# A change to a kernel

A Trainium2 kernel in Tile. Each change is traced through the code before it is run; then its result is given, and at the end why.

## The inputs

From the reference program:

~~~python
D_MODEL = 1024
BATCH = 1
SEQ = 1024
DEPTH = 1
DEC_BATCH = 8
DEC_SEQ = 1
PAST_LEN = 8192
PAGE_SIZE = 128
A_HEADS = 4
A_DK = 128
A_DV = 128
A_KWIDTH = A_HEADS * A_DK
A_WIDTH = A_HEADS * A_DV
CONV_WIDTH = 4
CONV_CH = 2 * A_KWIDTH + A_WIDTH
DELTA_CHUNK = 64
B_GROUPS = 4
B_WIDTH = D_MODEL // 2
B_CHUNK = 128
MEM_LEN = 256
C_HEADS = 4
C_DH = 128
C_WIDTH = C_HEADS * C_DH
N_BRANCH = 3
EPS = 1e-6
SPLIT_SIZES = (A_KWIDTH, A_KWIDTH, A_WIDTH, A_HEADS, A_HEADS, A_WIDTH,
               B_WIDTH, B_WIDTH, B_WIDTH, C_WIDTH, C_WIDTH, N_BRANCH * D_MODEL)
IN_COLS = sum(SPLIT_SIZES)
kernel_name = "hybrid_delta_chunkmlp_memxattn_step"
_first_inputs = setup_inputs
_narrow_inputs = setup_inputs
~~~

The reference program's inputs, by name, type and shape:

~~~text
x_prompt: float32 [1, 1024, 1024]
x_sample: float32 [8, 1, 1024]
cache_mem_k: float32 [1, 8, 256, 4, 128]
cache_mem_v: float32 [1, 8, 256, 4, 128]
state_delta: float32 [1, 8, 4, 128, 128]
state_conv: float32 [1, 8, 3, 1536]
mem_prompt: float32 [1, 256, 1024]
norm_g: float32 [1, 1024]
w_in: float32 [1, 1024, 7688]
conv_w: float32 [1, 4, 1536]
a_log: float32 [1, 4]
dt_bias: float32 [1, 4]
a_norm_g: float32 [1, 128]
ln_v_g: float32 [1, 512]
ln_v_b: float32 [1, 512]
w_spatial: float32 [1, 4, 128, 128]
b_spatial: float32 [1, 4, 128]
mem_norm_g: float32 [1, 1024]
w_mem_kv: float32 [1, 1024, 1024]
w_br_a: float32 [1, 512, 1024]
w_br_b: float32 [1, 512, 1024]
w_br_c: float32 [1, 512, 1024]
b_gate: float32 [1, 3, 1024]
w_out: float32 [1, 1024, 1024]
final_norm_g: float32 [1024]
~~~

## The kernel

This version passes the check below. Parts that the changes do not touch are left out, as marked.

~~~python
from contextlib import ExitStack
import numpy as np
import concourse.bass as bass
import concourse.bacc as bacc
import concourse.tile as tile
from concourse import mybir
from concourse._compat import with_exitstack
from concourse.bass_utils import run_bass_kernel_spmd
from concourse.masks import make_identity
F32 = mybir.dt.float32
F32R = mybir.dt.float32r
I32 = mybir.dt.int32
AF = mybir.ActivationFunctionType
ALU = mybir.AluOpType
AX = mybir.AxisListType
PSUM = bass.MemoryType.PSUM
DRAM = bass.MemoryType.DRAM
P = 128
D = 1024
T = 1024
NB = 8
NT = T + NB
KT = D // P
NW = 344
NS = 3
H = 4
CC = 8
MEM = 256
EPS = 1e-6
DKS = 128 ** -0.5
NEG = -1.0e30
PARTS = [slice(0, 256), slice(256, 512), slice(512, 768), slice(768, NT)]
O_Q, O_K, O_V, O_AB, O_AG = 0, 512, 1024, 1536, 1544
O_BU, O_BV, O_BG, O_CQ, O_CG, O_MG = 2056, 2568, 3080, 3592, 4104, 4616
_INS = [
# ... lines 36 to 59 left out
_OUTS = [
# ... lines 61 to 70 left out
def lay_in(inputs):
    a = {n: np.asarray(v) for n, v in inputs.items()}
    def by_part(v):
        return v.reshape(-1, P).T
    out = dict(a)
    x = np.concatenate([a["x_prompt"].reshape(T, D), a["x_sample"].reshape(NB, D)])
    x = x.T.reshape(KT, P, NT).transpose(1, 0, 2)
    out["x_t"] = np.concatenate([x[:, :, s].reshape(P, -1) for s in PARTS], axis=1)
    w = a["w_in"].reshape(D, 7688)
    def tiles(w):
        return w.reshape(-1, P, w.shape[1] // P, P).transpose(2, 1, 0, 3).reshape(w.shape[1] // P, P, -1)
    kv = a["w_mem_kv"].reshape(D, D)
    v = kv[:, 512:].reshape(4, 2, P, 512).transpose(0, 2, 1, 3).reshape(4, P, -1)
    out["w_tiles"] = np.concatenate([tiles(w[:, :O_AB]), tiles(w[:, O_AG:]), tiles(kv[:, :512]), v])
    out["w_ab"] = w[:, O_AB:O_AG].reshape(KT, P, 8).transpose(1, 0, 2)
    out["w_br"] = np.stack([tiles(a[n].reshape(512, D)) for n in ("w_br_a", "w_br_b", "w_br_c")])
    out["mem_t"] = a["mem_prompt"].reshape(MEM, D).T.reshape(KT, P, MEM).transpose(1, 0, 2)
    out["cols"] = np.concatenate(
        [by_part(a[n]) for n in ("norm_g", "mem_norm_g", "b_gate", "conv_w", "a_norm_g")], axis=1
    )
    out["conv_old"] = a["state_conv"].reshape(24, 12, P).transpose(2, 1, 0)
    out["w_spatial_t"] = a["w_spatial"].reshape(H, P, P).transpose(2, 0, 1)
    return {n: np.ascontiguousarray(out[n].reshape(shape)) for n, shape in _INS}
def lay_out(r):
    new = r["conv_new"].T
    return (
# ... lines 97 to 102 left out
        r["sd_sample"].reshape(1, NB, H, P, P),
        np.concatenate([r["conv_kept"], new[3:, None]], axis=1).reshape(1, NB, 3, 1536),
        r["cv_sample"].reshape(1, NB, 1, 512),
    )
class Streams:
    def __init__(self):
        self.items = []
    def add(self, gen):
        self.items.append([gen, 0])
    def tick(self):
        for it in list(self.items):
            if it[1] > 0:
                it[1] -= 1
                continue
            try:
                it[1] = next(it[0]) or 0
            except StopIteration:
                self.items.remove(it)
    def until(self, cond):
        while not cond():
            assert self.items
            self.tick()
@with_exitstack
def tile_mixer_step(ctx: ExitStack, tc: tile.TileContext, a):
    nc = tc.nc
    V, S, G, PE, SP = nc.vector, nc.scalar, nc.gpsimd, nc.tensor, nc.sync
    ctx.enter_context(tc.manual_schedule())
    run = Streams()
    tick = run.tick
    done = set()
    def pool(name, bufs=1, **kw):
        return tc.tile_pool(name=name, bufs=bufs, **kw)
    def scoped(st, name, bufs=1, side="left"):
        return st.enter_context(pool(name, bufs, side=side, reuse_waits="tile"))
    const = ctx.enter_context(pool("const"))
    hst = ExitStack()
    big = scoped(hst, "big", side="right")
    wp = ctx.enter_context(pool("wp", 2))
    sm = ctx.enter_context(pool("sm", 2))
    dr = ctx.enter_context(pool("dr", 1, space=DRAM))
    ps = ctx.enter_context(pool("ps", 1, space=PSUM))
    def pj():
        return ps.tile([P, 512], F32, tag="pj", name="pj", bufs=2)
    def tp():
        return ps.tile([P, 512], F32, tag="tp", name="tp", bufs=2)
    def dl():
        return ps.tile([P, 512], F32, tag="dl", name="dl", bufs=4)
    def f32(ap):
        return ap.bitcast(F32)
    def split(hi, lo, src):
        S.copy(out=hi, in_=src)
        V.tensor_tensor(out=lo, in0=src, in1=f32(hi), op=ALU.subtract)
    def rsqrt_ops(out, x, tag):
        t = sm.tile([P, x.shape[1]], F32, tag=tag + "_t", name="rs_t")[: x.shape[0]]
        yield V.tensor_scalar(
            out=out.bitcast(I32), in0=x.bitcast(I32), scalar1=-0.5,
            scalar2=float(0x5F3759DF), op0=ALU.mult, op1=ALU.add,
        )
        for _ in range(3):
            yield V.tensor_tensor(out=t, in0=out, in1=out, op=ALU.mult)
            yield V.scalar_tensor_tensor(out=t, in0=t, scalar=0.5, in1=x, op0=ALU.mult, op1=ALU.mult)
            yield V.scalar_tensor_tensor(
                out=out, in0=t, scalar=1.5, in1=out, op0=ALU.subtract, op1=ALU.mult, reverse0=True
            )
    def rsqrt(out, x, tag):
        for _ in rsqrt_ops(out, x, tag):
            pass
    def rsqrt_slow(out, x, tag, per=4):
        for i, _ in enumerate(rsqrt_ops(out, x, tag)):
            if i % per == per - 1:
                yield
    ident = const.tile([P, P], F32, name="ident")
    make_identity(nc, ident)
    ones = const.tile([P, P], F32, name="ones")
    G.memset(ones, 1.0)
    colv = const.tile([P, 89], F32, name="colv")
    c_mn, c_bg, c_cw, c_an = 8, 16, 40, 88
    hTh = big.tile([P, KT, NT], F32R, name="hTh")
    hTl = big.tile([P, KT, NT], F32R, name="hTl")
    def transpose(out, in_):
        p = in_.shape[0]
        PE.transpose(out, in_, ident[:p, :p])
    gate_col = [(br, f) for br in (0, 2, 1) for f in range(KT)]
    n_gate = [1]
    def gates(n):
        n_gate[0] += n
        return [("gate", i) for i in range(n_gate[0] - n, n_gate[0])]
# ... lines 190 to 205 left out
    def w_of(kind, i):
        if kind == "br":
            br, f = gate_col[i]
            return a["w_br"][br, f], H
        if kind == "gate":
            br, f = gate_col[i]
            return a["w_tiles"][36 + br * KT + f], KT
        return a["w_tiles"][tile0[kind] + i], KT
    order = [(k, i) + w_of(k, i) for k, i in sum(plan_a, []) + plan_c + plan_m]
    raws, splits, w_pos = {}, {}, [0]
    def w_load(i, eng=None):
        if i < len(order) and i not in raws:
            nk = order[i][3]
            raws[i] = wp.tile([P, KT, P], F32, tag="raw", name="raw", bufs=4)[:, :nk]
            (eng or S).dma_start(out=raws[i].rearrange("p k n -> p (k n)"), in_=order[i][2])
    def w_split(i, slow=True, eng=V, pool=wp):
        if i < len(order) and i not in splits:
            nk = order[i][3]
            hi = pool.tile([P, KT, P], F32R, tag="whi", name="whi")[:, :nk]
            lo = pool.tile([P, KT, P], F32R, tag="wlo", name="wlo")[:, :nk]
            splits[i] = (hi, lo)
            S.copy(out=hi, in_=raws[i])
            if slow:
                yield
            eng.tensor_tensor(out=lo, in0=raws[i], in1=f32(hi), op=ALU.subtract)
    def w_next(*key, now=False):
        i = w_pos[0]
        w_pos[0] += 1
        assert order[i][:2] == key
        w_load(i + 2)
        w_load(i + 3)
        for _ in w_split(i, slow=False):
            pass
        def ahead():
            if not now:
                yield
            yield from w_split(i + 1)
        run.add(ahead())
        return splits.pop(i)
    def mm3(out, wh, wl, rh, rl, nk, ticks=True):
        ops = [(w(k), r(k)) for w, r in ((wh, rh), (wh, rl), (wl, rh)) for k in range(nk)]
        for i, (w, r) in enumerate(ops):
            PE.matmul(out, lhsT=w, rhs=r, start=(i == 0), stop=(i == len(ops) - 1))
            if ticks and i % 6 == 5:
                tick()
    def h_group(w, n, sl=None):
        sl = sl or slice(n * NW, (n + 1) * NW)
        o = pj()[:, :sl.stop - sl.start]
        mm3(o, lambda k: w[0][:, k], lambda k: w[1][:, k], lambda k: hTh[:, k, sl], lambda k: hTl[:, k, sl], KT)
        return sl, o
    def project(kind, i, evac):
        w = w_next(kind, i)
        for n in range(NS):
            evac(n, *h_group(w, n))
    def spread(np_, rs, tiles):
        t = dl()
        at = 0
        for i, n in tiles:
            dg = np_.tile([P, P], F32, tag="dg", name="dg", bufs=2)[:n, :n]
            V.tensor_scalar(out=dg, in0=ident[:n, :n], scalar1=rs[:n, i:i + 1], scalar2=None, op0=ALU.mult)
            PE.matmul(t[:, at:at + n], lhsT=ones[:n], rhs=dg, start=True, stop=True)
            at += n
        return t[:, :at]
    def scale(x, r, col, k):
        V.scalar_tensor_tensor(
            out=x[:, k], in0=x[:, k], scalar=colv[:, col + k:col + k + 1], in1=r, op0=ALU.mult, op1=ALU.mult
        )
    def mem_norm(np_, srcs, dst_h, dst_l):
        ss = np_.tile([P, 2], F32, tag="nss", name="mss")
        r = np_.tile([P, 2], F32, tag="nrs", name="mrs")
        xt = np_.tile([P, KT, MEM], F32, name="memT", bufs=1)
        xs = []
        for i, src in enumerate(srcs):
            x = np_.tile([P, D], F32, tag="x", name="x")
            SP.dma_start(out=x, in_=src)
            xs.append(x)
        SP.dma_start(out=xt, in_=a["mem_t"])
        yield 6
        for i, x in enumerate(xs):
            S.activation(out=x, in_=x, func=AF.Square, accum_out=ss[:, i:i + 1])
            yield 1
        V.tensor_scalar(out=ss, in0=ss, scalar1=1.0 / D, scalar2=EPS, op0=ALU.mult, op1=ALU.add)
        yield from rsqrt_slow(r, ss, "m", 2)
        t = spread(np_, r, [(0, P), (1, P)])
        yield 1
        for b in range(2):
            ks = slice(b * 4, b * 4 + 4)
            for k in range(b * 4, b * 4 + 4):
                scale(xt, t, c_mn, k)
                if k % 2:
                    yield
            split(dst_h[:, ks], dst_l[:, ks], xt[:, ks])
            yield 1
        done.add("mem")
    warm = const.tile([P, 1], F32, name="warm")
    S.activation(out=warm, in_=ones[:, 0:1], func=AF.Silu)
    nst = ExitStack()
    np_ = scoped(nst, "norm", side="right")
    srcs = [a["x_prompt"][i * P:(i + 1) * P] for i in range(CC)] + [a["x_sample"]]
    rows = [P] * CC + [NB]
    part = PARTS
    in_part = [(0, 1), (2, 3), (4, 5), (6, 7, 8)]
    xT = [np_.tile([P, KT, s.stop - s.start], F32, name=f"xT{n}") for n, s in enumerate(part)]
    xin = {}
    def x_load(*tiles):
        for i in tiles:
            x = xin[i] = np_.tile([P, D], F32, tag="x", name="x", bufs=5)
            SP.dma_start(out=x[:rows[i]], in_=srcs[i])
    def xt_load(n):
        SP.dma_start(
            out=xT[n].rearrange("p k n -> p (k n)"), in_=a["x_t"][:, KT * part[n].start:KT * part[n].stop]
        )
    x_load(0, 1)
    xt_load(0)
    SP.dma_start(out=colv, in_=a["cols"])
    w_load(0, SP)
    x_load(2, 3)
    w_load(1, SP)
    xt_load(1)
    w_load(2, SP)
    x_load(4)
    nss = np_.tile([P, 9], F32, name="nss")
    nrs = np_.tile([P, 9], F32, name="nrs")
    V.memset(nss, 1.0)
    xst = ExitStack()
    xp = scoped(xst, "xp")
    scT = xp.tile([P, 12, 24], F32, name="scT")
    wab = xp.tile([P, KT, 8], F32, name="wab")
    wab2 = xp.tile([P, KT, 16], F32R, name="wab2")
    def n_square(i):
        x = xin[i][:rows[i]]
        S.activation(out=x, in_=x, func=AF.Square, accum_out=nss[:rows[i], i:i + 1])
    def n_newton(n):
        sl = slice(in_part[n][0], in_part[n][-1] + 1)
        x = nss[:, sl]
        V.tensor_scalar(out=x, in0=x, scalar1=1.0 / D, scalar2=EPS, op0=ALU.mult, op1=ALU.add)
        yield from rsqrt_ops(nrs[:, sl], x, f"n{n}")
    def n_split(n, b, eng=V):
        ks = slice(b * 4, b * 4 + 4)
        x, hi, lo = xT[n][:, ks], hTh[:, ks, part[n]], hTl[:, ks, part[n]]
        S.copy(out=hi, in_=x)
        eng.tensor_tensor(out=lo, in0=x, in1=f32(hi), op=ALU.subtract)
    def n_part(n):
        x = xT[n]
        r = spread(np_, nrs, [(i, rows[i]) for i in in_part[n]])
        yield
        for k in range(KT):
            scale(x, r, 0, k)
            if k % 2:
                yield
        n_split(n, 0)
        n_split(n, 1)
        done.add(("norm", n))
    n_square(0)
    n_square(1)
    for _ in n_newton(0):
        pass
    wsp = [w_split(0, eng=G), w_split(1, eng=G)]
    next(wsp[0])
    for _ in n_part(0):
        pass
    next(wsp[0], None)
    next(wsp[1])
    n_square(2)
    n_square(3)
    next(wsp[1], None)
    for _ in w_split(2, slow=False, eng=G, pool=np_):
        pass
    xt_load(2)
    x_load(5, 6)
    xt_load(3)
    x_load(7, 8)
    w_load(3)
    SP.dma_start(out=wab, in_=a["w_ab"])
    SP.dma_start(out=scT, in_=a["conv_old"])
    SP.dma_start(out=a["conv_kept"], in_=a["state_conv"][:, 1:3, :])
    def norm_gen():
        for n in range(1, 4):
            yield
            for i, _ in enumerate(n_newton(n)):
                if i % 4 == 3:
                    yield
            yield from n_part(n)
            if n < 3:
                for i in in_part[n + 1]:
                    n_square(i)
        split(wab2[:, :, 0:8], wab2[:, :, 8:16], wab)
    run.add(norm_gen())
    ya_d, bv_d, ug_d, yc_d, yb_d = (
        [dr.tile([P, NT], F32, name=f"{n}{h}") for h in range(H)] for n in ("ya", "bv", "ug", "yc", "yb")
    )
    gate_d = {}
    def stage():
        return wp.tile([P, NT], F32, tag="stg", name="stg", bufs=3)
    def bc4(x):
        return x.unsqueeze(2).to_broadcast([P, x.shape[1], P])
    dst = ExitStack()
    kq_t, v_t, kq_s = {}, {}, {}
    xraw = {}
    def conv_gen(ti, dstk, raw, key):
        SP.dma_start(out=a["conv_new"][ti * P:(ti + 1) * P], in_=raw[:, T:T + 3 + NB])
        cw = [colv[:, c_cw + j * 12 + ti:c_cw + j * 12 + ti + 1] for j in range(4)]
        d = dstk[:, :T]
        s = scT[:, ti].rearrange("p (b j) -> p j b", j=3)
        e = dstk[:, T:NT]
        if key[0] == "q":
            tmp = xp.tile([P, T], F32, tag="cvt", name="cvt", bufs=1)
            for j in range(4):
                for c in range(0, T, 512):
                    cs = slice(c, c + 512)
                    x = raw[:, j + c:j + c + 512]
                    o = tmp[:, cs] if j else d[:, cs]
                    G.tensor_tensor(out=o, in0=x, in1=cw[j].to_broadcast([P, 512]), op=ALU.mult)
                    if j:
                        G.tensor_tensor(out=d[:, cs], in0=d[:, cs], in1=o, op=ALU.add)
        else:
            V.tensor_scalar(out=d, in0=raw[:, 0:T], scalar1=cw[0], scalar2=None, op0=ALU.mult)
        V.tensor_scalar(out=e, in0=s[:, 0], scalar1=cw[0], scalar2=None, op0=ALU.mult)
        yield
        for j in range(1, 4):
            if key[0] != "q":
                V.scalar_tensor_tensor(out=d, in0=raw[:, j:j + T], scalar=cw[j], in1=d, op0=ALU.mult, op1=ALU.add)
            x = s[:, j] if j < 3 else raw[:, 3 + T:3 + NT]
            V.scalar_tensor_tensor(out=e, in0=x, scalar=cw[j], in1=e, op0=ALU.mult, op1=ALU.add)
            yield 1
        yield 10 if key[0] == "q" else 2
        S.activation(out=dstk, in_=dstk, func=AF.Silu)
        done.add(key)
    def qkv_tile(name, h):
        if name == "k":
            kq_t[h] = xp.tile([P, 2, NT], F32, tag="kq", name="kq")
            v_t[h] = xp.tile([P, NT], F32, tag="vt", name="vt")
        ti, dstk = {
            "k": (4 + h, kq_t[h][:, 0]),
            "v": (8 + h, v_t[h]),
            "q": (h, kq_t[h][:, 1]),
        }[name]
        raw = xp.tile([P, 3 + NT], F32, tag="xraw", name="xraw", bufs=2)
        G.memset(raw[:, 0:3], 0.0)
        def evac(n, sl, o):
            S.copy(out=raw[:, 3 + sl.start:3 + sl.stop], in_=o)
            if n == NS - 1:
                run.add(conv_gen(ti, dstk, raw, (name, h)))
        return evac
    bv0 = stage()
    evacs = [
        qkv_tile("k", 0), qkv_tile("v", 0), lambda n, sl, o: S.copy(out=bv0[:, sl], in_=o),
    ]
    w_pos[0] = 3
    w3 = [splits.pop(i) for i in range(3)]
    for n in range(4):
        run.until(lambda: ("norm", n) in done)
        for i, (w, ev) in enumerate(zip(w3, evacs)):
            ev(NS - 1 if n == 3 else 0, *h_group(w, n, part[n]))
            if n == 3 and i == 0:
                w_load(4)
            if n == 3 and i == 1:
                for _ in w_split(3, slow=False):
                    pass
    SP.dma_start(out=bv_d[0], in_=bv0)
    run.until(lambda: not any(g for g in run.items if g[0].__name__ == "norm_gen"))
    nst.close()
    project("q", 0, qkv_tile("q", 0))
    dp = scoped(dst, "dp")
    mask = dp.tile([P, P], F32, name="mask")
    G.memset(mask, 0.0)
    G.affine_select(
        out=mask, in_=mask, pattern=[[1, P]], compare_op=ALU.is_ge, fill=NEG, base=0, channel_multiplier=-1
    )
    ut = dp.tile([P, P], F32, name="ut")
    G.affine_select(
        out=ut, in_=ones, pattern=[[1, P]], compare_op=ALU.is_ge, fill=0.0, base=0, channel_multiplier=-1
    )
    al_bc = dp.tile([P, 2, H], F32, name="al_bc")
    SP.dma_start(out=al_bc[:, 0], in_=a["a_log"].partition_broadcast(P))
    SP.dma_start(out=al_bc[:, 1], in_=a["dt_bias"].partition_broadcast(P))
    U = dp.tile([P, CC, P], F32, name="U")
    G.memset(U, 0.0)
    TA = dp.tile([64, CC, 64], F32, name="TA")
    G.memset(TA, 0.0)
    ab = dp.tile([16, 9 * P], F32, tag="r", name="ab")
    G.memset(ab[:, NT:], 0.0)
    beta = dp.tile([P, H, 9], F32, name="beta")
    g = dp.tile([P, H, 9], F32, name="g")
    gc = dp.tile([P, H, CC], F32, name="gc")
    eg = dp.tile([P, H, CC], F32, name="eg")
    egl = dp.tile([P, H, CC], F32, name="egl")
    ekd = dp.tile([P, H, CC], F32, name="ekd")
    gcd = dr.tile([32, P], F32, name="gcd")
    bs = dp.tile([P, H, NB], F32, name="bs")
    as_ = dp.tile([P, H, NB], F32, name="as_")
    for n in range(NS):
        sl = slice(n * NW, (n + 1) * NW)
        o = pj()[:16, :NW]
        for k in range(KT):
            PE.matmul(o, lhsT=wab2[:, k], rhs=hTh[:, k, sl], start=(k == 0), stop=False)
            PE.matmul(o, lhsT=wab2[:, k], rhs=hTl[:, k, sl], start=False, stop=(k == KT - 1))
            if k % 3 == 2:
                tick()
        S.copy(out=ab[:, sl], in_=o)
    def gates_gen():
        sel = dp.tile([16, 8], F32, name="sel")
        V.tensor_tensor(out=sel, in0=ident[:16, 0:8], in1=ident[:16, 8:16], op=ALU.add)
        yield
        t = tp()
        for i in range(9):
            PE.matmul(t[:, i * 8:(i + 1) * 8], lhsT=ab[:, i * P:(i + 1) * P], rhs=sel, start=True, stop=True)
        abt = dp.tile([P, 2, H, 9], F32, name="abt")
        V.tensor_copy(out=abt, in_=t[:, :72].rearrange("p (i t h) -> p t h i", i=9, t=2))
        yield
        S.activation(out=beta, in_=abt[:, 0], func=AF.Exp, scale=-1.0)
        z = abt[:, 1]
        V.tensor_tensor(out=z, in0=z, in1=al_bc[:, 1].unsqueeze(2).to_broadcast([P, H, 9]), op=ALU.add)
        e1 = dp.tile([P, H, 9], F32, name="e1")
        V.tensor_scalar(out=e1, in0=z, scalar1=-1.0, scalar2=None, op0=ALU.mult)
        V.tensor_tensor(out=e1, in0=z, in1=e1, op=ALU.min)
        S.activation(out=e1, in_=e1, func=AF.Exp)
        S.activation(out=al_bc[:, 0], in_=al_bc[:, 0], func=AF.Exp)
        yield
        V.tensor_scalar(out=beta, in0=beta, scalar1=1.0, scalar2=None, op0=ALU.add)
        V.reciprocal(out=beta, in_=beta)
        s1 = dp.tile([P, H, 9], F32, name="s1")
        V.tensor_scalar(out=s1, in0=e1, scalar1=2.0, scalar2=None, op0=ALU.add)
        V.reciprocal(out=s1, in_=s1)
        V.tensor_tensor(out=s1, in0=s1, in1=e1, op=ALU.mult)
        s2 = dp.tile([P, H, 9], F32, name="s2")
        V.tensor_tensor(out=s2, in0=s1, in1=s1, op=ALU.mult)
        V.tensor_scalar(out=e1, in0=s2, scalar1=2.0 / 17.0, scalar2=None, op0=ALU.mult)
        yield
        for m in range(15, 1, -2):
# ... lines 536 to 538 left out
        V.scalar_tensor_tensor(out=e1, in0=e1, scalar=2.0, in1=s1, op0=ALU.add, op1=ALU.mult)
        V.scalar_tensor_tensor(out=z, in0=z, scalar=0.0, in1=e1, op0=ALU.max, op1=ALU.add)
# ... lines 541 to 543 left out
        gp = dp.tile([P, H, CC], F32, name="gp")
        V.tensor_copy(out=gp, in_=g[:, :, :CC])
        gpf = gp.rearrange("p h c -> p (h c)")
        yield 3
        t = tp()
        PE.matmul(t[:, 0:32], lhsT=ut, rhs=gpf, start=True, stop=True)
        PE.matmul(t[:, 32:64], lhsT=ones, rhs=gpf, start=True, stop=True)
        PE.matmul(t[:32, 128:256], lhsT=gpf, rhs=ut, start=True, stop=True)
        gcr = dp.tile([32, P], F32, name="gcr")
        S.copy(out=gcr, in_=t[:32, 128:256])
        SP.dma_start(out=gcd, in_=gcr)
        sbg = dr.tile([NB, 2, H], F32, name="sbg")
        SP.dma_start(out=sbg[:, 0], in_=beta[:NB, :, 8])
        SP.dma_start(out=sbg[:, 1], in_=g[:NB, :, 8])
        tg = t[:, 32:64].rearrange("p (h c) -> p h c", h=H)
        V.tensor_copy(out=gc, in_=t[:, 0:32].rearrange("p (h c) -> p h c", h=H))
        V.tensor_tensor(out=ekd, in0=tg, in1=gc, op=ALU.subtract)
        S.activation(out=egl, in_=tg, func=AF.Exp)
        S.activation(out=eg, in_=gc, func=AF.Exp)
        S.activation(out=ekd, in_=ekd, func=AF.Exp)
        sbb = dp.tile([P, NB, 2, H], F32, name="sbb")
        SP.dma_start(out=sbb, in_=sbg.rearrange("b t h -> (b t h)").partition_broadcast(P))
        done.add("gates")
        yield 5
        V.tensor_copy(out=bs, in_=sbb[:, :, 0].rearrange("p b h -> p h b"))
        S.activation(out=as_, in_=sbb[:, :, 1].rearrange("p b h -> p h b"), func=AF.Exp)
        done.add("sgates")
    ag_t = {}
    def sample_gen(h):
        kq, vs = kq_s[h]
        ks, qs = kq[:, 0], kq[:, 1]
        st = dp.tile([P, NB, P], F32, tag="st", name="st")
        SP.dma_start(out=st, in_=a["state_delta"][:, h].rearrange("b k v -> k b v"))
        pr = sm.tile([P, 3, NB], F32, tag="pr", name="pr")
        V.tensor_tensor(out=pr[:, 0], in0=ks, in1=ks, op=ALU.mult)
        V.tensor_tensor(out=pr[:, 1], in0=qs, in1=qs, op=ALU.mult)
        V.tensor_tensor(out=pr[:, 2], in0=ks, in1=qs, op=ALU.mult)
        yield 1
        t = tp()
        PE.matmul(t[:, 0:24], lhsT=ones, rhs=pr.rearrange("p t b -> p (t b)"), start=True, stop=True)
        ssn = sm.tile([P, 24], F32, tag="ssn", name="ssn")
        V.tensor_scalar(out=ssn, in0=t[:, 0:24], scalar1=EPS, scalar2=None, op0=ALU.add)
        kqd = sm.tile([P, NB], F32, tag="kqd", name="kqd")
        V.tensor_copy(out=kqd, in_=t[:, 16:24])
        yield
        rn = sm.tile([P, 16], F32, tag="rn", name="rn")
        yield from rsqrt_slow(rn, ssn[:, 0:16], "ds")
        V.tensor_scalar(out=rn[:, 8:16], in0=rn[:, 8:16], scalar1=DKS, scalar2=None, op0=ALU.mult)
        kqn = sm.tile([P, 2, NB], F32, tag="kqn", name="kqn")
        V.tensor_tensor(out=kqn, in0=kq, in1=rn.rearrange("p (t b) -> p t b", t=2), op=ALU.mult)
        V.tensor_tensor(out=kqd, in0=kqd, in1=rn[:, 0:8], op=ALU.mult)
        V.tensor_tensor(out=kqd, in0=kqd, in1=rn[:, 8:16], op=ALU.mult)
        yield 1
        while "sgates" not in done:
            yield
        r = tp()[:, 0:16].rearrange("p (b t) -> p t b", t=2)
        for b in range(NB):
            PE.matmul(r[:, :, b], lhsT=st[:, b], rhs=kqn[:, :, b], start=True, stop=True)
        d = sm.tile([P, NB], F32, tag="dd", name="dd")
        V.tensor_tensor(out=d, in0=r[:, 0], in1=as_[:, h], op=ALU.mult)
        o = sm.tile([P, NB], F32, tag="do", name="do")
        V.tensor_tensor(out=o, in0=r[:, 1], in1=as_[:, h], op=ALU.mult)
        V.tensor_tensor(out=d, in0=vs, in1=d, op=ALU.subtract)
        V.tensor_tensor(out=d, in0=d, in1=bs[:, h], op=ALU.mult)
        yield
        V.tensor_tensor(out=kqd, in0=kqd, in1=d, op=ALU.mult)
        V.tensor_tensor(out=o, in0=o, in1=kqd, op=ALU.add)
        o2 = sm.tile([P, NB], F32, tag="do2", name="do2")
        V.tensor_tensor(out=o2, in0=o, in1=o, op=ALU.mult)
        yield 1
        t = tp()
        PE.matmul(t[:, 0:8], lhsT=ones, rhs=o2, start=True, stop=True)
        transpose(t[:NB, P:2 * P], d)
        drow = dp.tile([NB, P], F32, tag="drow", name="drow", bufs=2)
        S.copy(out=drow, in_=t[:NB, P:2 * P])
        V.tensor_scalar(out=o2, in0=t[:, 0:8], scalar1=1.0 / P, scalar2=EPS, op0=ALU.mult, op1=ALU.add)
        dd = dr.tile([NB, P], F32, tag="ddr", name="ddr", bufs=4)
        SP.dma_start(out=dd, in_=drow)
        dbc = dp.tile([P, NB, P], F32, tag="dbc", name="dbc")
        SP.dma_start(out=dbc, in_=dd.rearrange("b v -> (b v)").partition_broadcast(P))
        ro = sm.tile([P, NB], F32, tag="dro", name="dro")
        yield
        yield from rsqrt_slow(ro, o2, "do")
        V.tensor_tensor(out=o, in0=o, in1=ro, op=ALU.mult)
        yield
        V.tensor_tensor(out=st, in0=st, in1=bc4(as_[:, h]), op=ALU.mult)
# ... lines 630 to 636 left out
        SP.dma_start(out=a["sd_sample"][:, h].rearrange("b k v -> k b v"), in_=st)
        while ("ag", h) not in done:
            yield
        V.scalar_tensor_tensor(
            out=ag_t[h][:, T:NT], in0=o, scalar=colv[:, c_an:c_an + 1], in1=ag_t[h][:, T:NT], op0=ALU.mult, op1=ALU.mult
        )
        done.add(("sample", h))
    def junk():
        return dp.tile([P, P], F32, tag="junk", name="junk", bufs=2)
    def delta_gen(h):
        while not {("k", h), ("v", h), ("q", h), "gates"} <= done:
            yield
        yield 1
        kq, vt = kq_t[h], v_t[h]
        kqs = sm.tile([P, 2, NB], F32, tag="kqs", name="kqs")
        G.tensor_copy(out=kqs, in_=kq[:, :, T:NT])
        vss = sm.tile([P, NB], F32, tag="vss", name="vss")
        G.tensor_copy(out=vss, in_=vt[:, T:NT])
        kq_s[h] = (kqs, vss)
        gcb = dp.tile([P, CC, P], F32, tag="gcb", name="gcb")
        SP.dma_start(out=gcb, in_=gcd[h * CC:(h + 1) * CC].rearrange("c i -> (c i)").partition_broadcast(P))
        E = dp.tile([P, CC, P], F32, tag="E", name="E")
        ss = sm.tile([P, 2, CC], F32, tag="ss", name="ss")
        Kg = dp.tile([P, CC, P], F32, tag="Kg", name="Kg")
        kd = dp.tile([P, CC, P], F32, tag="kd", name="kd")
        r = dp.tile([P, CC, P], F32, tag="r", name="r")
        ssk = sm.tile([P, CC], F32, tag="ssk", name="ssk")
        cj = sm.tile([P, CC], F32, tag="cj", name="cj")
        ck = sm.tile([P, CC], F32, tag="ck", name="ck")
        nk = sm.tile([P, CC], F32, tag="nk", name="nk")
        halves = [slice(0, 4), slice(4, 8)]
        kt = []
        for cs in halves:
            t = dl().rearrange("p (c n) -> p c n", c=4)
            kt.append(t)
            for c in range(4):
                cc = cs.start + c
                transpose(t[:, c], kq[:, 0, cc * P:(cc + 1) * P])
            for c in range(4):
                cc = cs.start + c
                S.activation(out=junk(), in_=t[:, c], func=AF.Square, accum_out=ss[:, 0, cc:cc + 1])
            V.tensor_tensor(out=Kg[:, cs], in0=t, in1=bc4(eg[:, h, cs]), op=ALU.mult)
            yield 1
        for c in range(CC):
            V.scalar_tensor_tensor(
                out=E[:, c], in0=gcb[:, c], scalar=gc[:, h, c:c + 1], in1=mask, op0=ALU.subtract, op1=ALU.add
            )
            if c % 4 == 3:
                yield
        S.activation(out=E, in_=E, func=AF.Exp)
        S.activation(out=gcb, in_=gcb, func=AF.Exp)
        V.tensor_scalar(out=ssk, in0=ss[:, 0], scalar1=EPS, scalar2=None, op0=ALU.add)
        V.reciprocal(out=cj, in_=ssk)
        V.tensor_tensor(out=cj, in0=cj, in1=beta[:, h, :CC], op=ALU.mult)
        V.tensor_tensor(out=ck, in0=cj, in1=ekd[:, h], op=ALU.mult)
        yield
        LA = dp.tile([P, 2, CC, P], F32, tag="LA", name="LA")
        for c in range(CC):
            t = dl()[:, :256].rearrange("p (t i) -> p t i", t=2)
            sl = slice(c * P, (c + 1) * P)
            PE.matmul(t, lhsT=kq[:, 0, sl], rhs=kq[:, :, sl], start=True, stop=True)
            V.scalar_tensor_tensor(
# ... lines 699 to 701 left out
            if c % 2 == 1:
                yield
        bsl = [slice(32 * b, 32 * b + 32) for b in range(4)]
        b0, b1, b2, b3 = bsl
        ld = dr.tile([CC, 4, 32, 32], F32, tag="ld", name="ld", bufs=2)
        for b in range(4):
            SP.dma_start(out=ld[:, b].rearrange("c j i -> j c i"), in_=LA[bsl[b], 0, :, bsl[b]])
        Lt = dp.tile([P, 32, 32], F32, tag="E", name="Lt")
# ... lines 710 to 712 left out
        X = dp.tile([P, 8, 32], F32, tag="X", name="X")
        G.memset(X, 0.0)
        for q in range(4):
            G.memset(X[bsl[q]].rearrange("p m i -> p (m i)")[:, q:256:36], 1.0)
        for cs, t in zip(halves, kt):
            V.tensor_tensor(out=kd[:, cs], in0=t, in1=bc4(ck[:, cs]), op=ALU.mult)
            yield
        yield from rsqrt_slow(nk, ssk, "nk")
        V.tensor_tensor(out=nk, in0=nk, in1=ssk, op=ALU.mult)
# ... lines 722 to 739 left out
        V.tensor_tensor(out=gcb, in0=qg, in1=gcb, op=ALU.mult)
        yield
        ssq = sm.tile([P, CC], F32, tag="ssq", name="ssq")
        V.tensor_scalar(out=ssq, in0=ss[:, 1], scalar1=EPS, scalar2=None, op0=ALU.add)
        rq = sm.tile([P, CC], F32, tag="rq", name="rq")
        yield from rsqrt_slow(rq, ssq, "rq")
        V.tensor_scalar(out=rq, in0=rq, scalar1=DKS, scalar2=None, op0=ALU.mult)
        yield 2
        for j in range(31):
            m, n = j // 4 + 1, 31 - j
            tm = dp.tile([P, 256], F32, tag="itmp", name="itmp", bufs=2)[:, :m * n].rearrange("p (m n) -> p m n", m=m)
# ... lines 751 to 759 left out
        ud = dr.tile([CC, 4, 8, 4, 32], F32, tag="ud", name="ud", bufs=2)
# ... lines 761 to 766 left out
        T2 = dp.tile([P, CC, 32], F32, tag="T2", name="T2")
        V.transpose(out=TA[b0, :, b0], in_=U[b0, :, b0])
        V.transpose(out=T2[b2], in_=U[b2, :, b2])
        V.transpose(out=TA[b1, :, b1], in_=U[b1, :, b1])
        yield 1
        pn = dp.tile([P, CC, 32], F32, tag="pn", name="pn")
# ... lines 773 to 777 left out
        S.mul(out=pn[b1], in_=t1[b1], mul=-1.0)
        V.tensor_scalar(out=pn[b3], in0=t2[b3], scalar1=-1.0, scalar2=None, op0=ALU.mult)
# ... lines 780 to 786 left out
        V.tensor_copy(out=TA[b1, :, b0], in_=t3[b1, 0])
        S.copy(out=U[b2, :, b3], in_=t4[b2])
        S.copy(out=U[b0, :, b1], in_=t3[b0, 1])
        yield 1
        lo_, hi_ = slice(0, 64), slice(64, 128)
        p2 = dp.tile([P, CC, 64], F32, tag="p2", name="p2")
# ... lines 793 to 795 left out
        S.mul(out=p2[hi_], in_=t1[hi_], mul=-1.0)
# ... lines 797 to 800 left out
        V.tensor_copy(out=U[lo_, :, hi_], in_=t1[lo_])
# ... lines 802 to 810 left out
        sso = sm.tile([P, CC], F32, tag="sso", name="sso")
        Sc = None
        for c in range(CC):
# ... lines 814 to 817 left out
            y = dp.tile([P, P], F32, tag="y", name="y", bufs=2)
# ... lines 819 to 822 left out
            Sn = dp.tile([P, P], F32, tag="S", name="S", bufs=2)
# ... lines 824 to 835 left out
        SP.dma_start(out=a["sd_prompt"][h], in_=Sc)
        ms = sm.tile([P, CC], F32, tag="ms", name="ms")
        V.tensor_tensor(out=ms, in0=rq, in1=rq, op=ALU.mult)
        V.tensor_tensor(out=ms, in0=ms, in1=sso, op=ALU.mult)
        V.tensor_scalar(out=ms, in0=ms, scalar1=1.0 / P, scalar2=EPS, op0=ALU.mult, op1=ALU.add)
        ro = sm.tile([P, CC], F32, tag="ro", name="ro")
        yield from rsqrt_slow(ro, ms, "ro")
        V.tensor_tensor(out=ro, in0=ro, in1=rq, op=ALU.mult)
        V.tensor_tensor(out=o_t, in0=o_t, in1=bc4(ro), op=ALU.mult)
# ... lines 845 to 858 left out
        SP.dma_start(out=ya_d[h], in_=ag_t[h])
        done.add(("delta", h))
    def delta_all():
        yield from gates_gen()
        for h in range(H):
            yield from delta_gen(h)
    def gate_tile(i, t):
        br, f = gate_col[i]
        b = c_bg + br * 8 + f
        project("gate", i, lambda n, sl, o: S.copy(out=t[:, sl], in_=o))
        return dict(out=t, in_=t, func=AF.Sigmoid, bias=colv[:, b:b + 1])
    def gate_spill(i, t, act):
        yield 2
        S.activation(**act)
        gate_d[i] = dr.tile([P, NT], F32, name=f"gate{i}")
        SP.dma_start(out=gate_d[i], in_=t)
    ug_t = {}
    def job(kind, i):
        if kind in ("k", "v", "q"):
            project(kind, i, qkv_tile(kind, i))
        elif kind == "ag":
            t = dp.tile([P, NT], F32, tag="agt", name="agt", bufs=2)
# ... lines 881 to 905 left out
    kTh = kvp.tile([P, H, MEM], F32R, name="kTh")
    kTl = kvp.tile([P, H, MEM], F32R, name="kTl")
    vh = kvp.tile([P, 2, H, P], F32R, name="vh")
    vl = kvp.tile([P, 2, H, P], F32R, name="vl")
    kst = ExitStack()
    mnp = scoped(kst, "memkv", 2, side="right")
    memTh = mnp.tile([P, KT, MEM], F32R, name="memTh", bufs=1)
    memTl = mnp.tile([P, KT, MEM], F32R, name="memTl", bufs=1)
# ... lines 914 to 916 left out
    wsT = bp.tile([P, H, P], F32, name="wsT")
    SP.dma_start(out=wsT, in_=a["w_spatial_t"])
    ws00 = bp.tile([NB, 2, H], F32, name="ws00")
    SP.dma_start(out=ws00[:, 0], in_=a["w_spatial"][:, 0, 0].partition_broadcast(NB))
    SP.dma_start(out=ws00[:, 1], in_=a["b_spatial"][:, 0].partition_broadcast(NB))
    bsp = bp.tile([P, H, P], F32, name="bsp")
    SP.dma_start(out=bsp, in_=a["b_spatial"].rearrange("g t -> (g t)").partition_broadcast(P))
    ln_bc = bp.tile([P, 2, 512], F32, name="ln_bc")
    SP.dma_start(out=ln_bc[:, 0], in_=a["ln_v_g"].partition_broadcast(P))
    SP.dma_start(out=ln_bc[:, 1], in_=a["ln_v_b"].partition_broadcast(P))
# ... lines 927 to 931 left out
    def b_gen():
        yield 14
        vn = []
        def b_load(i):
            n = P if i < 8 else NB
            bt = bp.tile([P, H, P], F32, tag="bt", name="bt", bufs=2)[:, :, :n]
            for g_ in range(H):
                SP.dma_start(out=bt[:, g_], in_=bv_d[g_][:, i * P:i * P + n])
            return bt
        nxt = b_load(0)
        yield 3
        for i in range(9):
# ... lines 944 to 950 left out
            v = bp.tile([P, 512], F32, name=f"vn{i}")[:n]
            S.copy(out=v, in_=t)
            yield 1
            st6 = sm.tile([P, 6], F32, tag="st6", name="st6")[:n]
            V.bn_stats(out=st6, in_=v)
            mv = sm.tile([P, 2], F32, tag="mv", name="mv")[:n]
            V.bn_aggr(out=mv, in_=st6)
            ve = sm.tile([P, 1], F32, tag="ve", name="ve")[:n]
            V.tensor_scalar(out=ve, in0=mv[:, 1:2], scalar1=EPS, scalar2=None, op0=ALU.add)
            yield
            rs = sm.tile([P, 1], F32, tag="lrs", name="lrs")[:n]
# ... lines 962 to 968 left out
        SP.dma_start(out=a["cv_sample"], in_=vn[8])
        sv = bp.tile([P, H, P], F32, tag="bt", name="sv", bufs=2)[:NB]
# ... lines 971 to 974 left out
        V.tensor_tensor(out=sv, in0=sv, in1=ws00[:, 1].unsqueeze(2).to_broadcast([NB, H, P]), op=ALU.add)
        yield
        for g_ in range(H):
            ug = bp.tile([P, NT], F32, tag="ug", name="ug")
# ... lines 979 to 981 left out
            for half in range(2):
# ... lines 983 to 986 left out
                s = bp.tile([P, 512], F32, tag="sp", name="sp")
# ... lines 988 to 1000 left out
    vrow = mnp.tile([P, 2, 512], F32, name="vrow", bufs=1)
    v_ps = []
    def v_gen():
        for m in range(2):
            S.copy(out=vrow[:, m], in_=v_ps[m])
            yield
            split(vh[:, m], vl[:, m], vrow[:, m].rearrange("p (h d) -> p h d", h=H))
            yield
        SP.dma_start(out=a["mv_prompt"].rearrange("(m p) c -> p m c", p=P), in_=vrow)
        done.add("v")
    def kv_job(j):
        run.until(lambda: "mem" in done)
        w = w_next("kv", j, now=True)
        if j < H:
            o = pj()[:, :MEM]
            mm3(o, lambda k: w[0][:, k], lambda k: w[1][:, k], lambda k: memTh[:, k], lambda k: memTl[:, k], KT)
            kv = mnp.tile([P, MEM], F32, tag="kvT", name="kvT")
# ... lines 1018 to 1041 left out
    def sm_max(s, n):
        mx = sm.tile([P, 1], F32, tag="mx", name="mx", bufs=3)[:n]
        V.tensor_reduce(out=mx, in_=s, axis=AX.X, op=ALU.max, negate=True)
        V.tensor_scalar(out=mx, in0=mx, scalar1=DKS, scalar2=None, op0=ALU.mult)
        return mx
    def sm_exp(p, s, mx):
        su = sm.tile([P, 1], F32, tag="sum", name="sum", bufs=3)[: s.shape[0]]
        S.activation(out=p, in_=s, func=AF.Exp, bias=mx, scale=DKS, accum_out=su)
        return su
    def sm_norm(p, su):
        V.reciprocal(out=su, in_=su)
        V.tensor_scalar(out=p, in0=p, scalar1=su, scalar2=None, op0=ALU.mult)
    q_t, y_t = {}, {}
    def cache_load(src, h, hb):
        t = cp.tile([P, 4, 2, P], F32, tag="kv", name="kvt", bufs=3)
        for m in range(2):
            SP.dma_start(
                out=t[:, :, m], in_=src[hb * 4:hb * 4 + 4, m * P:(m + 1) * P, h].rearrange("b p d -> p b d")
            )
        return t
    def csample_gen(h):
# ... lines 1063 to 1069 left out
        qrow = cp.tile([NB, MEM], F32, tag="qp", name="qrow")[:, :P]
        S.copy(out=qrow, in_=t[:NB, :P])
        qd = dr.tile([NB, P], F32, tag="qd", name="qd", bufs=4)
        SP.dma_start(out=qd, in_=qrow)
        qb = cp.tile([P, NB, P], F32, tag="qb", name="qb")
        SP.dma_start(out=qb, in_=qd.rearrange("b v -> (b v)").partition_broadcast(P))
        vts = [cache_load(a["cache_mem_v"], h, 0)]
        yield 6
        sc = sm.tile([P, 2, NB], F32, tag="sc", name="sc")
# ... lines 1079 to 1093 left out
        pb = cp.tile([NB, MEM], F32, tag="qp", name="pb")
# ... lines 1095 to 1101 left out
        pT = cp.tile([P, 2, NB, 32], F32, tag="pTs", name="pTs")
        G.memset(pT, 0.0)
        V.tensor_copy(out=pT[:, :, :, 0], in_=t[:, :2 * NB].rearrange("p (m b) -> p m b", m=2))
        yield 2
        so = cp.tile([P, 2, P], F32, tag="so", name="so")
# ... lines 1107 to 1127 left out
    def att_gen(h):
        qh, ql, _ = q_t[h]
        pth, ptl, tt = {}, {}, {}
        pq = {}
        for i in range(CC + 3):
            if i < CC:
# ... lines 1134 to 1138 left out
                p = cp.tile([P, MEM], F32, tag="p", name="p", bufs=4)
# ... lines 1140 to 1142 left out
            if i >= 3:
                j = i - 3
                half, jj = j // 4, j % 4
                if jj == 0:
                    pth[half] = cp.tile([P, 2, 512], F32R, tag="pth", name="pth")
                    ptl[half] = cp.tile([P, 2, 512], F32R, tag="ptl", name="ptl")
# ... lines 1149 to 1170 left out
        SP.dma_start(out=yc_d[h], in_=y_t[h])
        done.add(("att", h))
    def cq(h):
        qh = cp.tile([P, NT], F32R, tag="qh", name="qh")
        ql = cp.tile([P, NT], F32R, tag="ql", name="ql")
        qsm = sm.tile([P, NB], F32, tag="qsm", name="qsm")
        q_t[h] = (qh, ql, qsm)
        def evac(n, sl, o):
            split(qh[:, sl], ql[:, sl], o)
            if n == NS - 1:
                S.copy(out=qsm, in_=o[:, NW - NB:])
                done.add(("cq", h))
                run.add(att_gen(h))
        project("cq", h, evac)
    def cg(h):
        yf = stage()
        y_t[h] = yf
        def evac(n, sl, o):
            S.copy(out=yf[:, sl], in_=o)
            if n == NS - 1:
                S.activation(out=yf, in_=yf, func=AF.Silu)
                done.add(("cg", h))
        project("cg", h, evac)
    def csample_all():
        for h in range(H):
            yield from csample_gen(h)
# ... lines 1197 to 1200 left out
    def load_y(yp, src, br):
        hs, ls = [], []
        for k in range(H):
            raw = stage()
            SP.dma_start(out=raw, in_=src[k])
            hi = yp.tile([P, NT], F32R, tag=f"yh{k}", name=f"yh{k}")
            lo = yp.tile([P, NT], F32R, tag=f"yl{k}", name=f"yl{k}")
# ... lines 1208 to 1228 left out
    merged = mp.tile([P, KT, NT], F32, name="merged")
    y2st = ExitStack()
    sgs = {}
    def gate_load(i):
        if i in gate_d and i not in sgs:
            sgs[i] = stage()
            SP.dma_start(out=sgs[i], in_=gate_d[i])
# ... lines 1236 to 1251 left out
    def wo_gen(ks):
        for k in ks:
            p = op if k else op1
            raw = op1.tile([P, D], F32, tag="wor", name="wor")
            SP.dma_start(out=raw, in_=wo_v[:, k])
            hi = p.tile([P, D], F32R, name=f"woh{k}", bufs=1)
            lo = p.tile([P, D], F32R, name=f"wol{k}", bufs=1)
# ... lines 1259 to 1265 left out
    def m_split(i, ks=slice(0, KT)):
        if i not in m_hl:
            m_hl[i] = [op1.tile([P, KT, P], F32R, tag=n, name=n, bufs=2) for n in ("mh", "ml")]
        mh, ml = m_hl[i]
        split(mh[:, ks], ml[:, ks], merged[:, ks, i * P:(i + 1) * P])
# ... lines 1271 to 1277 left out
    for i in range(3 * KT):
# ... lines 1279 to 1281 left out
        if i == 2 * KT:
            run.until(lambda: 1 in y_hl)
            y2st.close()
            op1 = scoped(mst, "op1", 2)
            op = ctx.enter_context(pool("op", 2, side="right", reuse_waits="tile"))
            run.add(wo_gen(range(KT)))
        gate_load(i)
# ... lines 1289 to 1292 left out
    fg_bc = op.tile([P, D], F32, name="fg_bc", bufs=1)
    SP.dma_start(out=fg_bc, in_=a["final_norm_g"].partition_broadcast(P))
    sel8 = op.tile([16, NB], F32, name="sel8", bufs=1)
    V.tensor_tensor(out=sel8, in0=ident[:16, 0:8], in1=ident[:16, 8:16], op=ALU.add)
    halves = [slice(0, 512), slice(512, 1024)]
    def finish(i, o, xr, n):
        yo = op1.tile([P, D], F32, tag="wor", name="junk")[:n]
        ss = sm.tile([P, 2], F32, tag="fss", name="fss")[:n]
# ... lines 1301 to 1308 left out
        V.tensor_tensor(out=yo[:, 512:], in0=xr[:, 512:], in1=fg_bc[:n, 512:], op=ALU.mult)
# ... lines 1310 to 1313 left out
        r = sm.tile([P, 1], F32, tag="frs", name="frs")[:n]
        yield from rsqrt_slow(r, ss[:, 1:2], "n")
        out = a["y_prompt"][i * P:(i + 1) * P] if i < 8 else a["y_sample"]
        S.mul(out=yo[:, 512:], in_=yo[:, 512:], mul=r)
        S.dma_start(out=out[:, 512:], in_=yo[:, 512:])
# ... lines 1319 to 1321 left out
        SP.dma_start(out=out[:, :512], in_=yo[:, :512])
    def x_again(src, n):
        xr = stage()[:n, :D]
        SP.dma_start(out=xr, in_=src)
        return xr
    m_split(0, slice(KT - 1, KT))
    run.until(lambda: KT - 1 in wo)
    for i in range(CC):
# ... lines 1330 to 1341 left out
        if i == CC - 2:
            xs_ = x_again(srcs[8], NB)
            ms_ = op.tile([P, KT, 16], F32R, name="msamp", bufs=1)
            split(ms_[:, :, 0:8], ms_[:, :, 8:16], merged[:, :, T:NT])
            o = []
            s16 = op1.tile([P, D], F32, tag="wor", name="s16")[:16]
# ... lines 1348 to 1363 left out
def kernel(**inputs):
# ... lines 1365 to 1367 left out
    for name, shape in _INS:
        aps[name] = nc.dram_tensor(name, list(shape), F32, kind="ExternalInput").ap()
    for name, shape in _OUTS:
        aps[name] = nc.dram_tensor(name, list(shape), F32, kind="ExternalOutput").ap()
# ... lines 1372 to 1377 left out
~~~

## The check

Each version is built for the chip and then run in the instruction-level simulator with its race detector on. The run must end, and the outputs must be finite and agree with the reference within bounds. A version can fail by a data race, a semaphore race, a deadlock, NaN or inf, wrong values, a read of memory that it has not written, or a refusal by the build. The simulator fills memory that was never written with NaN and refuses most reads of bytes that still belong to an earlier tile. Tile gives a tile its slot at its first write; tiles of one tag take their slots in the order in which the code first writes them, while other ready work may be reordered; a deadlock over slots is found when the kernel is built. The race detector takes semaphore waits and drains, with what follows from them, as order. Queue order serves between TensorE's matmuls and transposes, except in the row-tile case below; on another engine it does not order a compute instruction's write after an earlier compute instruction's read, whatever the distance. It also counts as data races, when nothing orders them, two engines on one PSUM bank and 32-partition quadrant, reads included; two matmuls from different row tiles of one tiling mode into one bank and quadrant; and two Pool instructions in which different Q7 cores both read or both write the same 16 partitions, the cores being counted from each operand's start partition. A wait on an engine's compute instruction covers its earlier compute instructions. Most reads of SBUF or PSUM bytes last written under another tensor's name are refused, padding included.

## Change 1, to the kernel above

~~~diff
--- before.py
+++ after.py
@@ -315,82 +315,69 @@
         SP.dma_start(
             out=xT[n].rearrange("p k n -> p (k n)"), in_=a["x_t"][:, KT * part[n].start:KT * part[n].stop]
         )
-    x_load(0, 1)
     xt_load(0)
     SP.dma_start(out=colv, in_=a["cols"])
     w_load(0, SP)
-    x_load(2, 3)
+    x_load(0, 1)
     w_load(1, SP)
     xt_load(1)
     w_load(2, SP)
+    x_load(2, 3)
+    xt_load(2)
     x_load(4)
+    xt_load(3)
     nss = np_.tile([P, 9], F32, name="nss")
     nrs = np_.tile([P, 9], F32, name="nrs")
     V.memset(nss, 1.0)
+    rbc = np_.tile([P, NT], F32, name="rbc")
     xst = ExitStack()
     xp = scoped(xst, "xp")
     scT = xp.tile([P, 12, 24], F32, name="scT")
     wab = xp.tile([P, KT, 8], F32, name="wab")
     wab2 = xp.tile([P, KT, 16], F32R, name="wab2")
-    def n_square(i):
-        x = xin[i][:rows[i]]
-        S.activation(out=x, in_=x, func=AF.Square, accum_out=nss[:rows[i], i:i + 1])
+    def n_square(*tiles):
+        for i in tiles:
+            x = xin[i][:rows[i]]
+            S.activation(out=x, in_=x, func=AF.Square, accum_out=nss[:rows[i], i:i + 1])
     def n_newton(n):
         sl = slice(in_part[n][0], in_part[n][-1] + 1)
         x = nss[:, sl]
         V.tensor_scalar(out=x, in0=x, scalar1=1.0 / D, scalar2=EPS, op0=ALU.mult, op1=ALU.add)
-        yield from rsqrt_ops(nrs[:, sl], x, f"n{n}")
-    def n_split(n, b, eng=V):
-        ks = slice(b * 4, b * 4 + 4)
-        x, hi, lo = xT[n][:, ks], hTh[:, ks, part[n]], hTl[:, ks, part[n]]
-        S.copy(out=hi, in_=x)
-        eng.tensor_tensor(out=lo, in0=x, in1=f32(hi), op=ALU.subtract)
-    def n_part(n):
-        x = xT[n]
-        r = spread(np_, nrs, [(i, rows[i]) for i in in_part[n]])
-        yield
+        for _ in rsqrt_ops(nrs[:, sl], x, f"n{n}"):
+            pass
+        for i in in_part[n]:
+            dg = np_.tile([P, P], F32, tag="dg", name="dg", bufs=3)[:rows[i], :rows[i]]
+            V.tensor_scalar(
+                out=dg, in0=ident[:rows[i], :rows[i]], scalar1=nrs[:rows[i], i:i + 1], scalar2=None, op0=ALU.mult
+            )
+            dgs[i] = dg
+    def n_spread(n):
+        t = tp()[:, :part[n].stop - part[n].start]
+        at = 0
+        for i in in_part[n]:
+            PE.matmul(t[:, at:at + rows[i]], lhsT=ones[:rows[i]], rhs=dgs[i], start=True, stop=True)
+            at += rows[i]
+        S.copy(out=rbc[:, part[n]], in_=t)
+    def hi_raw(n):
         for k in range(KT):
-            scale(x, r, 0, k)
-            if k % 2:
-                yield
-        n_split(n, 0)
-        n_split(n, 1)
-        done.add(("norm", n))
-    n_square(0)
-    n_square(1)
-    for _ in n_newton(0):
-        pass
-    wsp = [w_split(0, eng=G), w_split(1, eng=G)]
-    next(wsp[0])
-    for _ in n_part(0):
-        pass
-    next(wsp[0], None)
-    next(wsp[1])
-    n_square(2)
-    n_square(3)
-    next(wsp[1], None)
-    for _ in w_split(2, slow=False, eng=G, pool=np_):
-        pass
-    xt_load(2)
-    x_load(5, 6)
-    xt_load(3)
-    x_load(7, 8)
-    w_load(3)
-    SP.dma_start(out=wab, in_=a["w_ab"])
-    SP.dma_start(out=scT, in_=a["conv_old"])
-    SP.dma_start(out=a["conv_kept"], in_=a["state_conv"][:, 1:3, :])
-    def norm_gen():
-        for n in range(1, 4):
-            yield
-            for i, _ in enumerate(n_newton(n)):
-                if i % 4 == 3:
-                    yield
-            yield from n_part(n)
-            if n < 3:
-                for i in in_part[n + 1]:
-                    n_square(i)
-        split(wab2[:, :, 0:8], wab2[:, :, 8:16], wab)
-    run.add(norm_gen())
+            S.mul(out=hTh[:, k, part[n]], in_=xT[n][:, k], mul=colv[:, k:k + 1])
+    def lo_raw(n):
+        for k in range(KT):
+            V.scalar_tensor_tensor(
+                out=hTl[:, k, part[n]], in0=xT[n][:, k], scalar=colv[:, k:k + 1], in1=f32(hTh[:, k, part[n]]),
+                op0=ALU.mult, op1=ALU.subtract,
+            )
+    def n_scale(n):
+        for k in range(KT):
+            scale(xT[n], rbc[:, part[n]], 0, k)
+    def n_again(n):
+        for b in range(2):
+            ks = slice(b * 4, b * 4 + 4)
+            split(hTh[:, ks, part[n]], hTl[:, ks, part[n]], xT[n][:, ks])
+    dgs = {}
+    t = tp()
+    for i in range(12):
+        PE.matmul(t[:, :P], lhsT=ident, rhs=ones, start=True, stop=True)
     ya_d, bv_d, ug_d, yc_d, yb_d = (
         [dr.tile([P, NT], F32, name=f"{n}{h}") for h in range(H)] for n in ("ya", "bv", "ug", "yc", "yb")
     )
@@ -442,30 +429,101 @@
         }[name]
         raw = xp.tile([P, 3 + NT], F32, tag="xraw", name="xraw", bufs=2)
         G.memset(raw[:, 0:3], 0.0)
-        def evac(n, sl, o):
-            S.copy(out=raw[:, 3 + sl.start:3 + sl.stop], in_=o)
+        def evac(n, sl, o, scaled=True):
+            if scaled:
+                S.copy(out=raw[:, 3 + sl.start:3 + sl.stop], in_=o)
+            else:
+                V.tensor_tensor(out=raw[:, 3 + sl.start:3 + sl.stop], in0=o, in1=rbc[:, sl], op=ALU.mult)
             if n == NS - 1:
                 run.add(conv_gen(ti, dstk, raw, (name, h)))
         return evac
     bv0 = stage()
     evacs = [
-        qkv_tile("k", 0), qkv_tile("v", 0), lambda n, sl, o: S.copy(out=bv0[:, sl], in_=o),
+        qkv_tile("k", 0), qkv_tile("v", 0),
+        lambda n, sl, o, scaled: V.tensor_tensor(out=bv0[:, sl], in0=o, in1=rbc[:, sl], op=ALU.mult),
     ]
-    w_pos[0] = 3
+    held = {}
+    def raw_group(n, i, w):
+        o = (pj if n % 2 == 0 and i < 2 else dl)()[:, :part[n].stop - part[n].start]
+        sl = part[n]
+        mm3(o, lambda k: w[0][:, k], lambda k: w[1][:, k], lambda k: hTh[:, k, sl], lambda k: hTl[:, k, sl], KT)
+        held[n, i] = o
+    def raw_evac(n):
+        for i, ev in enumerate(evacs):
+            ev(NS - 1 if n == 3 else 0, part[n], held.pop((n, i)), False)
+    w_pos[0] = 4
+    wsp = [w_split(0), w_split(1), w_split(2, pool=np_)]
+    next(wsp[0])
+    hi_raw(0)
+    next(wsp[1])
+    lo_raw(0)
+    next(wsp[0], None)
+    next(wsp[1], None)
+    next(wsp[2])
+    next(wsp[2], None)
     w3 = [splits.pop(i) for i in range(3)]
+    raw_group(0, 0, w3[0])
+    hi_raw(1)
+    w_load(3, SP)
+    n_square(0, 1)
+    raw_group(0, 1, w3[1])
+    lo_raw(1)
+    raw_group(0, 2, w3[2])
+    n_newton(0)
+    x_load(5, 6)
+    hi_raw(2)
+    raw_group(1, 0, w3[0])
+    lo_raw(2)
+    n_square(2, 3)
+    raw_group(1, 1, w3[1])
+    n_spread(0)
+    raw_evac(0)
+    n_newton(1)
+    raw_group(1, 2, w3[2])
+    hi_raw(3)
+    n_square(4, 5)
+    lo_raw(3)
+    raw_group(2, 0, w3[0])
+    n_spread(1)
+    raw_evac(1)
+    n_newton(2)
+    x_load(7, 8)
+    w_load(4, SP)
+    w_load(5, SP)
+    SP.dma_start(out=wab, in_=a["w_ab"])
+    SP.dma_start(out=scT, in_=a["conv_old"])
+    SP.dma_start(out=a["conv_kept"], in_=a["state_conv"][:, 1:3, :])
+    raw_group(2, 1, w3[1])
+    n_square(6, 7, 8)
+    n_scale(0)
+    raw_group(2, 2, w3[2])
+    n_spread(2)
+    raw_evac(2)
+    n_newton(3)
+    raw_group(3, 0, w3[0])
+    for _ in w_split(3, slow=False):
+        pass
+    raw_group(3, 1, w3[1])
+    n_spread(3)
+    n_scale(1)
+    raw_group(3, 2, w3[2])
+    raw_evac(3)
+    SP.dma_start(out=bv_d[0], in_=bv0)
+    w = splits.pop(3)
+    e_q = qkv_tile("q", 0)
     for n in range(4):
-        run.until(lambda: ("norm", n) in done)
-        for i, (w, ev) in enumerate(zip(w3, evacs)):
-            ev(NS - 1 if n == 3 else 0, *h_group(w, n, part[n]))
-            if n == 3 and i == 0:
-                w_load(4)
-            if n == 3 and i == 1:
-                for _ in w_split(3, slow=False):
-                    pass
-    SP.dma_start(out=bv_d[0], in_=bv0)
-    run.until(lambda: not any(g for g in run.items if g[0].__name__ == "norm_gen"))
+        o = pj()[:, :part[n].stop - part[n].start]
+        sl = part[n]
+        mm3(o, lambda k: w[0][:, k], lambda k: w[1][:, k], lambda k: hTh[:, k, sl], lambda k: hTl[:, k, sl], KT)
+        e_q(NS - 1 if n == 3 else 0, sl, o, False)
+        n_again(n)
+        if n < 2:
+            n_scale(n + 2)
+        if n == 2:
+            for _ in w_split(4, slow=False):
+                pass
+            split(wab2[:, :, 0:8], wab2[:, :, 8:16], wab)
     nst.close()
-    project("q", 0, qkv_tile("q", 0))
     dp = scoped(dst, "dp")
     mask = dp.tile([P, P], F32, name="mask")
     G.memset(mask, 0.0)
~~~

### Trace

1. The hunks, in order.
- Loads: `xt_load(0)` now comes before `x_load(0, 1)`. `xt_load(2)` and `xt_load(3)` move up beside `x_load(4)`. Pool `norm`, tags `x` (5 slots) and `xT0..3`.
- `rbc` [128, 1032] F32 is added in `norm`. `n_square` takes several tiles. `n_newton` runs at once and writes `dg` tiles (3 slots).
- `n_spread` (PSUM tag `tp`), `hi_raw`, `lo_raw`, `n_scale` and `n_again` replace `n_split`, `n_part` and `norm_gen`. Twelve warm-up matmuls write an unread `tp` tile.
- `evac` gains `scaled`. With False, VectorE multiplies PSUM by `rbc`. The `bv0` lambda does the same.
- `raw_group` and `raw_evac` hold groups in `pj` (2 banks) and `dl` (4 banks). `w_pos[0]` goes from 3 to 4.
- The q0 projection becomes a loop before `nst.close()`, with `e_q = qkv_tile("q", 0)` (tag `xraw`, 2 slots).

2. Tag `x`: are the loads able to get slots? Tiles 0 to 4 fill the five. `x_load(5, 6)` follows `n_square(0, 1)`, and `x_load(7, 8)` follows `n_square(2, 3)`. Tile 5 is loaded before `n_square(4, 5)`, and 7 and 8 before `n_square(6, 7, 8)`. Tile 8 writes only 8 rows of `nss`, and `V.memset(nss, 1.0)` covers the rest.

3. Tag `dg`: tiles 0 and 1 are consumed by `n_spread(0)` before `n_newton(1)` writes 2 and 3. The last call writes 6, 7 and 8, three tiles in three slots, after `n_spread(2)` has read 4 and 5. Each `n_spread(n)` precedes `raw_evac(n)`, so every `rbc` part is written before it is read.

4. PSUM. Groups (0,0) and (0,1) take both `pj`. (0,2), (1,0), (1,1) and (1,2) take the four `dl`. (2,0) takes the first `pj` after `raw_evac(0)`, then (2,1) the second. (2,2) takes the `dl` of (0,2), already evacuated. (3,0) to (3,2) take the banks of row 1 after `raw_evac(1)`. No group needs a bank that is still held. `n_spread` has `tp` to itself.

5. Arithmetic. `hi_raw` writes the rounded `x*g`, and `lo_raw` computes `(x*g) - hi`. The row scale applies per column after the product, which is what `in1=rbc[:, sl]` gives. In the q loop `n_again(n)` follows the matmuls on part n. `n_scale(0)` and `n_scale(1)` are done before the loop, and 2 and 3 in its first two trips, so each part is scaled once before its `n_again`. VectorE has one PSUM input, in `in0`, which the Trainium skill's PSUM page permits.

6. Weights. `raw` has 4 slots, and `w_load(4, SP)` and `w_load(5, SP)` reuse those of 0 and 1, already split. `whi`/`wlo` in `wp` have 2: split 3 replaces split 0 after `raw_group(3, 0, ...)`, and split 4 replaces split 1 after `raw_group(3, 1, ...)`. The next `w_next` takes index 4, finds it in `splits`, and pops it.

7. Space with `norm` and `xp` both open, in bytes: const 1440, big 66048, wp 45152, xp 26720, norm 33024 + 20480 + 8192 + 1536 + 128 + 4128 = 67488. The sum is 206848. About 208 KiB leaves about 6000 for `sm`. Its printed tags, two slots of mostly 32 to 96 bytes, come to roughly 3500. Unprinted tags could add some, but the printed lines fit.

8. Tag `xraw`, 2 slots. The k0 tile takes one and the v0 tile the other, each first written by `G.memset(raw[:, 0:3], 0.0)`. The third tile of the tag is q0's, also first written by its memset, inside `qkv_tile`. Have all readers of k0's tile been issued by then?

9. Those readers are in `conv_gen`: the `conv_new` DMA, `in0=raw[:, 0:T]`, for j = 1, 2, 3 `in0=raw[:, j:j + T]`, and at j = 3 also `raw[:, 3 + T:3 + NT]`. They are issued only when `tick()` advances the generator. After the change `run.add(conv_gen(...))` for k0 and v0 happens in `raw_evac(3)`. The lines after it are the `bv0` multiply, `SP.dma_start(out=bv_d[0], in_=bv0)`, `w = splits.pop(3)` and `e_q = qkv_tile("q", 0)`. None of them ticks. The q0 memset is thus emitted with zero reads of either old tile emitted.

10. The old order, for comparison: k0's conv was added after its n = 3 group, and two more `h_group` calls followed. Each `mm3` has 24 matmuls and ticks at i = 5, 11, 17 and 23, so 8 ticks. The conv needs: tick 1 the DMA and j0; tick 2 j=1, then `yield 1`; tick 3 counts down; tick 4 j=2; tick 5 counts down; tick 6 j=3. All reads of k0's raw came before q0's memset. The change removes exactly those ticks.

11. Could the memset simply be delayed while the reads run? The kernel runs under `tc.manual_schedule()`, and the q0 tile needs its slot at this first write. The k0 tile is released only after its last accessor. Suppose only the Pool queue waited. In the q loop, n = 0 gives 4 ticks, reaching j=2 of k0's conv. Then `e_q(0, ...)` emits a VectorE write into q0's raw. The j=3 read of k0's raw is emitted on VectorE at a later tick, in trip n = 1. Under `tc.manual_schedule()` VectorE keeps the written order, so the write waits for the release, the release waits for the j=3 read, and that read stands behind the write. The cycle closes even on this lenient reading. The v0 slot gives no way out: its conv is at the same stage.

12. Remaining places. `wab` is loaded before its `split` at n == 2, and `scT` before the first conv tick. `rbc` is last read by `e_q` at n = 3, before `nst.close()`, and later `evac` calls use `scaled=True`. Nothing further is found there.

13. Weighing: operands, banks and values hold, and the space sum fits on the printed lines. The `xraw` rotation asks for a third slot while both existing tiles still have unissued reads, on every schedule that keeps the written order. The forecast is a slot deadlock, most likely found when the kernel is built.

Verdict before the run: it deadlocks (chance of passing: 4 in 100).

### Result

The version deadlocked.

~~~text
DeadlockException: Deadlock detected!
Tile xraw_682 (needed by I-683, InstMemset from kernel.py::431) is waiting for a slot of tag 'xraw' (without tag= or offset=, a tile's tag is its name) of pool 'xp' (bufs=2); all of that tag's slots are held by xraw_160, xraw_162.
Tile pj_778 (needed by I-779, InstMatmult from kernel.py::248) is waiting for a slot of tag 'pj' (without tag= or offset=, a tile's tag is its name) of pool 'ps' (bufs=2); all of that tag's slots are held by pj_684, pj_736.
If the tiles on a line above must be live at the same time, raise bufs= for their tag or give some of them another tag.
  line 1430, in kernel: with tile.TileContext(nc) as tc:
~~~

## Trying a fix

Steps 8 to 11 found it. `xraw_682`, first written by the memset at line 431, is q0's third tile; `xraw_160` and `xraw_162` are those of k0 and v0. The `pj_778` line follows: `pj_684` and `pj_736` await `e_q` evacuations, which write `xraw_682` too and so need the same slot.

~~~diff
--- before.py
+++ after.py
@@ -511,4 +511,5 @@
     SP.dma_start(out=bv_d[0], in_=bv0)
     w = splits.pop(3)
+    run.until(lambda: {("k", 0), ("v", 0)} <= done)
     e_q = qkv_tile("q", 0)
     for n in range(4):
~~~

Both convolutions now issue every read of their `xraw` tiles before q0's memset, so two slots serve. `scT` is already loaded, and only these two generators are pending, so `run.until` ends. No bytes or banks are added. The q loop then ticks an empty list until q0's conversion is queued at its last trip. What remains is a fault hidden behind the first: the space total rests on unprinted `sm` tags, and the early raw products have not run to the end. Chance of passing: 85 in 100.

The patched version passed the check.

The run confirms that two `xraw` slots serve once the reads are emitted, and shows no second fault; nothing was run on a chip. The patch cures the fault. In the written order, eleven ticks for k0 and v0 now come with no matmul between them. Waiting for `("k", 0)` alone would do by the code. "Steps 8 to 11 found it" takes in step 10, whose last sentence is false.

## Why change 1 failed

The rule is from the code and the message: `xraw` has `bufs=2`, and a third tile's first write waits until every accessor of an old tile is done. Under `tc.manual_schedule()` the written order stands. Before the change, the ticks of two `h_group` calls stood between adding k0's conv and q0's memset, and six ticks emit all reads of k0's raw.

On a chip. The build stops while the instructions are being ordered, so no program exists and nothing reaches a chip.

The trace in hindsight. Steps 8, 9 and 11 decided it. Step 10 is false in "The change removes exactly those ticks": the eight ticks of `raw_group(3, 1, ...)` and `raw_group(3, 2, ...)` still run, but before the convs are added. Step 4 is false in "`n_spread` has `tp` to itself": the twelve warm-up matmuls take a `tp` tile too. Step 4 also left out the q loop's `pj` groups, the message's second line. The sum of 206848 bytes in step 7 recounts correctly; its 3500 for `sm` was a guess over tags partly left out, and the patched version, with the same tiles, settles the doubt whether all of it fits.

To carry over. When a change moves the point at which a stream of deferred reads is added, count the ticks between that point and the first write of the tile that needs an old tile's slot. Reads that come later are no fault by themselves. Check whether a write of the new tile stands before an old tile's last read, on the same engine or through a chain of waits over several.
